# A change to a kernel

A Trainium2 kernel in raw Bass. Each change is traced through the code before it is run; then its result is given, and at the end why.

## The inputs

From the reference program:

~~~python
D_MODEL = 1024
BATCH = 1
SEQ = 1024
DEPTH = 2
CTX_LEN = 256
GRID_W = 64
N_MIXERS = 3
EPS = 1e-6
CONV_WIDTH = 31
HEAD_DIM = 64
N_Q_HEADS = D_MODEL // HEAD_DIM
N_KV_HEADS = N_Q_HEADS // 4
Q_PER_KV = N_Q_HEADS // N_KV_HEADS
WINDOW = 128
ATTN_BLOCK = 128
ROPE_BASE = 10000.0
GMLP_CHUNK = 128
GMLP_WIDTH = 2 * D_MODEL
GMLP_GROUP_DIM = 128
GMLP_GROUPS = GMLP_WIDTH // GMLP_GROUP_DIM
FFN_DIM = 2816
FFN_CONV_WIDTH = 3
kernel_name = "hybrid_interleaved_conv_swa_gmlp_dit"
_drawn_inputs = setup_inputs
def setup_inputs(seed: int = 0) -> dict:
    key = jax.random.key(seed)
    keys = jax.random.split(key, 32)
    ks = [keys[i] for i in range(32)]
    counter = [0]
    def nrm(shape, s):
        k = ks[counter[0]]
        counter[0] += 1
        return jax.random.normal(k, shape, jnp.float32) * s
    D = D_MODEL
    n_a = len(range(0, DEPTH, N_MIXERS))
    n_b = len(range(1, DEPTH, N_MIXERS))
    n_c = len(range(2, DEPTH, N_MIXERS))
    qkv_dim = (N_Q_HEADS + 2 * N_KV_HEADS) * HEAD_DIM
    return {
        "x": nrm((BATCH, SEQ, D), 1.0),
        "c": nrm((BATCH, D), 1.0),
        "ctx": nrm((BATCH, CTX_LEN, D), 1.0),
        "c_ctx": nrm((D,), 1.0),
        "ada_w": nrm((DEPTH, D, 6 * D), 0.5 * D ** -0.5),
        "ada_b": nrm((DEPTH, 6 * D), 0.02),
        "norm_g": 1.0 + nrm((DEPTH, 4, D), 0.02),
        "ffn_w_up": nrm((DEPTH, D, 2 * FFN_DIM), D ** -0.5),
        "ffn_conv_w": nrm((DEPTH, FFN_CONV_WIDTH, 2 * FFN_DIM), FFN_CONV_WIDTH ** -0.5),
        "ffn_conv_b": nrm((DEPTH, 2 * FFN_DIM), 0.02),
        "ffn_w_down": nrm((DEPTH, FFN_DIM, D), FFN_DIM ** -0.5),
        "cm_w_in": nrm((n_a, D, 2 * D), D ** -0.5),
        "cm_b_in": nrm((n_a, 2 * D), 0.02),
        "cm_dw_w": nrm((n_a, CONV_WIDTH, D), CONV_WIDTH ** -0.5),
        "cm_dw_b": nrm((n_a, D), 0.02),
        "cm_ln_g": 1.0 + nrm((n_a, D), 0.02),
        "cm_ln_b": nrm((n_a, D), 0.02),
        "cm_w_out": nrm((n_a, D, D), D ** -0.5),
        "cm_b_out": nrm((n_a, D), 0.02),
        "attn_w_qkv": nrm((n_b, D, qkv_dim), D ** -0.5),
        "attn_sink": nrm((n_b, N_Q_HEADS), 0.5),
        "attn_w_o": nrm((n_b, N_Q_HEADS * HEAD_DIM, D), D ** -0.5),
        "gm_w_in": nrm((n_c, D, 2 * GMLP_WIDTH), D ** -0.5),
        "gm_b_in": nrm((n_c, 2 * GMLP_WIDTH), 0.02),
        "gm_ln_g": 1.0 + nrm((n_c, GMLP_WIDTH), 0.02),
        "gm_ln_b": nrm((n_c, GMLP_WIDTH), 0.02),
        "gm_w_s": nrm((n_c, GMLP_GROUPS, GMLP_CHUNK, GMLP_CHUNK), GMLP_CHUNK ** -0.5),
        "gm_b_s": 1.0 + nrm((n_c, GMLP_GROUPS, GMLP_CHUNK), 0.02),
        "gm_w_out": nrm((n_c, GMLP_WIDTH, D), GMLP_WIDTH ** -0.5),
    }
def setup_inputs(seed=0):
    import zlib
    import numpy as np
    out = dict(_drawn_inputs(seed))
    spreads = {}
    factors = {'norm_g': 3.151,
     'ffn_conv_b': 5.347,
     'cm_b_in': 7.487,
     'cm_dw_b': 4.276,
     'cm_ln_g': 7.075,
     'cm_ln_b': 7.895,
     'cm_b_out': 4.562,
     'attn_sink': 64.0}
    for name, (base, spread) in spreads.items():
        noise = np.random.default_rng([zlib.crc32(name.encode()), seed]).standard_normal(out[name].shape)
        drawn = base * np.exp(spread * noise) if base else spread * noise
        out[name] = __import__('jax').numpy.asarray(drawn.astype(out[name].dtype))
    for name, factor in factors.items():
        out[name] = (out[name] * factor).astype(out[name].dtype)
    return out
~~~

## The kernel

This version passes the check below. Parts that the changes do not touch are left out, as marked.

~~~python
from contextlib import ExitStack
import numpy as np
import concourse.bass as bass
from concourse import mybir
ALU = mybir.AluOpType
ACT = mybir.ActivationFunctionType
F32 = mybir.dt.float32
F32R = mybir.dt.float32r
BF16 = mybir.dt.bfloat16
AX_X = mybir.AxisListType.X
ds = bass.ds
P = 128
D = 1024
KT = D // P
LAT, CTX = 1024, 256
TOK = LAT + CTX
FFN = 2816
FT = FFN // P
CW = 31
PAD = CW // 2
# ... lines 21 to 24 left out
BLK = 128
# ... lines 26 to 29 left out
N_MOD = 48
ADA_FIRST = 8
ADA_A, ADA_B, ADA_GAP, ADA_JOIN = 8, 24, 40, 42
GA, MIX, HALF, MIX1 = 660, 644, 640, 516
GB, MIXB = TOK - GA, TOK - MIX
ZA = PAD + MIX + PAD
ZB0 = MIX - PAD
ZC = LAT - ZB0 + PAD
ZB = ZC + CTX + PAD
# ... lines 39 to 46 left out
    at = 0
# ... lines 48 to 56 left out
def stream_units():
    at, out = 0, {}
# ... lines 59 to 64 left out
def plan():
    glu_a, glu_b = dict(t0=0, n=GA), dict(t0=GA, n=GB)
    mix_a, mix_b = dict(t0=0, n=MIX), dict(t0=MIX, n=MIXB)
    A, B = dict(t0=0, n=HALF), dict(t0=HALF, n=HALF)
    A1, B1, C1 = dict(t0=0, n=512), dict(t0=512, n=512), dict(t0=LAT, n=CTX)
    pre_gb = dict(kind="pre", layer=0, which=0, chunk=glu_b, w=GB, t="T", hosted=True)
    ln_a = dict(kind="ln", chunk=mix_a, hosted=True)
    ln_b = dict(kind="ln", chunk=mix_b, hosted=True, steps=6)
    join_b = dict(kind="join", layer=0, chunk=mix_b, w=HALF, t0=HALF, y="zB", sq=24, sums=21, updates=8, hosted=True)
# ... lines 74 to 80 stand in the diff
          dict(kind="glu", chunk=glu_b, pairs=8, units=[("glu", 0, 8)], ada=ADA_B, host=ln_a), ln_a,
          dict(kind="cm", chunk=mix_a, pairs=4, units=[("cm_out", 0, 4)], y="zA", sq=0, sums=0),
# ... lines 83 to 138 stand in the diff
    for x in ph:
        for name, _, n in x.get("units", []):
            if x["kind"] != "ffn":
# ... lines 142 to 148 left out
def backbone(nc, xT, wstream, adastream, vec, consts, bconsts, rope, out):
    ph, n_pairs, pair_tiles = plan()
    assert len(pair_tiles) == n_pairs
    with ExitStack() as ctx:
        at = [(nc.sbuf_base + 31) // 32 * 32]
# ... lines 154 to 158 left out
        def sb(name, shape, dt, offset):
            return nc.alloc_sbuf_tensor_at(name, shape, dt, offset=offset)
# ... lines 161 to 169 left out
        a_hi = sb("a_hi", [P, KT, GA], F32R, rX)
        a_lo = sb("a_lo", [P, KT, GA], F32R, rX + KT * GA * 4)
        ada_first = sb("ada_first", [P, ADA_FIRST, KT, 2 * P], F32, rX)
        assert 4 * ADA_FIRST * KT * 2 * P <= rAcc - rX
        zA = sb("zA", [P, KT, ZA], F32, rZA)
        zB = sb("zB", [P, KT, ZB], F32, rZB)
# ... lines 176 to 178 left out
        ug, uv, cg, cv = u_both[:, 0], u_both[:, 1], cgv[:, 0], cgv[:, 1]
# ... lines 180 to 182 left out
        T = sb("T", [P, KT, GA], F32, rT)
# ... lines 184 to 193 left out
        rB, rQ, rO, rR = rX + 42240, rX + 110976, rX + 94592, rX + 127360
        o32 = sb("o32", [P, KT, 512], F32, rO)
        rb = [sb(f"rb{j}", [P, 512], F32, rO + 8192 + 2048 * j) for j in range(2)]
# ... lines 197 to 202 stand in the diff
        rope_sb = sb("rope_sb", [P, 2, LAT], F32, rR)
        pT = sb("pT", [P, 5, QPK * BLK], F32, rR)
        wide = {"zA": zA, "zB": zB, "T": T, "y4": sb("y4", [P, KT, 516], F32, rB),
# ... lines 206 to 215 left out
        def wide_ap(name, w):
            if name == "T" and w == GB:
                return t_gb[:]
            return wide[name][:, :, 0:w]
        rms = sb("rms", [P, GA], F32, take(GA * 4))
# ... lines 221 to 223 left out
        mod = [sb(f"mod{l}", [P, 2, 48], F32, take(384)) for l in range(2)]
# ... lines 225 to 228 left out
        ones, ident, rot = (cst[:, i, :] for i in range(3))
        b_ident, mask_left, mask_right = (bcst[:, i, :] for i in range(3))
        PS = ctx.enter_context(nc.psum_tensor("PS", [P, 8, 512], F32))
        def sem(name):
            return ctx.enter_context(nc.semaphore(name))
        loaded = [sem(f"loaded{j}") for j in range(2)]
        hi_ready, lo_ready = sem("hi_ready"), sem("lo_ready")
        unit_done, evacuated = sem("unit_done"), sem("evacuated")
# ... lines 237 to 240 left out
        const_loaded, rope_loaded = sem("const_loaded"), sem("rope_loaded")
        h_loaded = [sem(f"h_loaded{n}") for n in range(2)]
        eps_set, pad_set = sem("eps_set"), sem("pad_set")
        norm_step = sem("norm_step")
        squared, summed, y_scaled, h_updated = sem("squared"), sem("summed"), sem("y_scaled"), sem("h_updated")
        in_normed, in_modulated, in_hi, in_lo = sem("in_normed"), sem("in_modulated"), sem("in_hi"), sem("in_lo")
# ... lines 247 to 250 left out
        zh_done, zl_done, y_added = sem("zh_done"), sem("zl_done"), sem("y_added")
        rot_done, rope_step = sem("rot_done"), sem("rope_step")
        k_hi, k_lo = sem("k_hi"), sem("k_lo")
        v_turned, v_stored = sem("v_turned"), sem("v_stored")
# ... lines 255 to 261 left out
        def above_zero(value):
            return not isinstance(value, int) or value > 0
# ... lines 264 to 284 left out
        def parted(ap2, w):
            return ap2.rearrange("p (a b) -> p a b", a=n_parts(w))
        def slot(j, w):
            a = n_parts(w)
            return PS[:, 2 * j:2 * j + a, 0:w // a]
# ... lines 290 to 301 left out
        def wide_rms(ap, w):
            return ap.unsqueeze(1).to_broadcast([P, KT, w])
        def two_rms(w):
            return rms[:, 0:w].unsqueeze(1).to_broadcast([P, 2, w])
        def conv_out(k):
            return zA[:, k, 0:MIX] if k < KT else zB[:, k - KT, 0:MIXB]
        def ring(x, k):
# ... lines 309 to 314 left out
            return acc[:, k % 2, 0:x.get("w", x["chunk"]["n"])]
        def ring_free(x, k):
            slots = dict(zA=8, zB=2, yA=4, yB=2, y4=8)[x["y"]]
# ... lines 318 to 323 stand in the diff
            if x["y"] == "yA":
                return t_wo[:, 2 * m:2 * m + 2]
            return (cgv if m % 2 == 0 else acc)[:, :, 0:HALF]
# ... lines 327 to 336 left out
        def _(sp):
# ... lines 338 to 385 left out
        def _(act):
            A = nc.scalar.activation
            def split(q, j):
                if isinstance(q, int) and q >= n_pairs:
                    return
                act.wait_ge(loaded[j], 16 * q + 16)
                if above_zero(2 * q + j - 1):
                    act.wait_ge(unit_done, 2 * q + j - 1)
                nt = tiles_of_pair(q)
                A(w_hi[:, j, 0:nt], raw[:, j, 0:nt], ACT.Copy).then_inc(hi_ready, 1)
# ... lines 396 to 400 left out
            def squares(x, src, t):
                if above_zero(x["s"]):
                    act.wait_ge(norm_step, x["s"])
                if above_zero(x["n"]):
                    act.wait_ge(in_lo, 4 * x["n"])
                A(t, src, ACT.Square).then_inc(norm_step, 1)
            def root(s, w, bank=4):
                act.wait_ge(norm_step, s)
                A(two(rms[:, 0:w], w), misc(w, bank), ACT.Sqrt, bias=eps_t[:]).then_inc(norm_step, 1)
            def chunk_of(x):
                return x["chunk"]["t0"], x.get("w", x["chunk"]["n"])
            def pre_squares(x):
                t0, w = chunk_of(x)
# ... lines 414 to 425 stand in the diff
                act.wait_ge(in_normed, 4 * n + m + 1)
                if m == 0:
                    act.wait_ge(mod_ready, 6 if layer else 2 + 2 * which)
                for k in range(2):
                    for o, width, cnd in segments(t0, w):
                        md = mod[layer][:, cnd, 24 * which:24 * which + 24]
                        f = 2 * m + k
                        last = A(tiles[:, k, o:o + width], tiles[:, k, o:o + width], ACT.Identity,
                                 scale=md[:, 8 + f:9 + f], bias=md[:, f:f + 1])
                last.then_inc(in_modulated, 1)
            def high_part(n, m, tiles):
                act.wait_ge(in_modulated, 4 * n + m + 1)
                A(a_hi[:, 2 * m:2 * m + 2, 0:tiles.shape[2]], tiles, ACT.Copy).then_inc(in_hi, 1)
            def pre_tiles(x, m, last_reader):
# ... lines 440 to 442 left out
                if m == 0 and above_zero(2 * last_reader):
                    act.wait_ge(unit_done, 2 * last_reader)
                high_part(x["n"], m, tiles)
            def post_squares(x):
                w = x["chunk"]["n"]
                if "after_ffn" in x:
                    act.wait_ge(y_added, x["d"])
                else:
                    act.wait_ge(evacuated, 2 * x["q"])
                squares(x, wide_ap(x["y"], w), wide_ap(x["t"], w))
            def store(x):
# ... lines 454 to 459 stand in the diff
                A(ring(x, k)[:, 0:x["w"]], h[:, k, x["t0"]:x["t0"] + x["w"]], ACT.Square).then_inc(squared, 1)
            def ln_silu(x, m):
                act.wait_ge(in_normed, 4 * x["n"] + m + 1)
# ... lines 463 to 465 left out
            def y_square(x, k):
                if above_zero(ring_free(x, k)):
                    act.wait_ge(summed, x["sums"] + ring_free(x, k))
                w = x["chunk"]["n"]
                A(ring(x, k)[:, 0:w], wide[x["y"]][:, k, 0:w], ACT.Square).then_inc(squared, 1)
            def cm_units(x):
                q0, w = x["q"], x["chunk"]["n"]
# ... lines 473 to 485 left out
            for x in ph:
# ... lines 487 to 537 left out
                        tiles = t_gb if host["kind"] == "pre" else t_mix
# ... lines 539 to 608 left out
                if kind == "ffn":
# ... lines 610 to 617 left out
                    for gi, (f0, nf) in enumerate(groups):
# ... lines 619 to 698 left out
                        def down(i, q=q, p=p, d=d, gi=gi, nf=nf):
                            q = q + i
                            for j in range(2):
# ... lines 702 to 720 left out
                                else:
# ... lines 722 to 725 left out
                                    dst = parted((ug, uv)[j][:, 0:n_out], n_out)
# ... lines 727 to 739 left out
                        if join and gi == end:
                            act.wait_ge(unit_done, 2 * x["inner"]["q"] + 8)
                            for m in range(4):
                                tiles = join_tiles(join, m)
                                modulate(join["n"], m, tiles, 0, 1, HALF)
                                high_part(join["n"], m, tiles)
# ... lines 746 to 793 stand in the diff
                        if above_zero(4 * (g - 3)):
                            act.wait_ge(scored, 4 * (g - 3))
                        if at_cut == 0:
                            act.wait_ge(norm_step, s)
                            act.wait_ge(rope_step, 3 * x["r"])
                            act.wait_ge(k_lo, x["k"])
                            act.wait_ge(unit_done, 2 * q0)
# ... lines 801 to 833 left out
        def _(dve):
            TT, TS, STT = nc.vector.tensor_tensor, nc.vector.tensor_scalar, nc.vector.scalar_tensor_tensor
            conv_at = [0]
            def split(q, j):
                if isinstance(q, int) and q >= n_pairs:
                    return
                dve.wait_ge(hi_ready, 2 * q + j + 1)
                nt = tiles_of_pair(q)
                TT(w_lo[:, j, 0:nt], raw[:, j, 0:nt], w_hi[:, j, 0:nt].bitcast(F32), ALU.subtract).then_inc(lo_ready, 1)
# ... lines 843 to 871 left out
            def sum_tiles(s, t):
                for i, n in enumerate((4, 2, 1)):
                    dve.wait_ge(norm_step, s + i)
                    TT(t[:, 0:n], t[:, 0:n], t[:, n:2 * n], ALU.add).then_inc(norm_step, 1)
            def invert(s, w):
                dve.wait_ge(norm_step, s)
                nc.vector.reciprocal(rms[:, 0:w], rms[:, 0:w]).then_inc(norm_step, 1)
# ... lines 879 to 900 left out
            def remainder(n, m, tiles):
                w = tiles.shape[2]
                dve.wait_ge(in_hi, 4 * n + m + 1)
                TT(a_lo[:, 2 * m:2 * m + 2, 0:w], tiles, a_hi[:, 2 * m:2 * m + 2, 0:w].bitcast(F32), ALU.subtract).then_inc(in_lo, 1)
            def pre_remainder(x, m):
                remainder(x["n"], m, wide_ap(x["t"], x["w"])[:, 2 * m:2 * m + 2])
            def post_scale(x):
                w = x["chunk"]["n"]
                y = wide_ap(x["y"], w)
                dve.wait_ge(norm_step, x["s"] + 7)
                TT(y, y, wide_rms(rms[:, 0:w], w), ALU.mult).then_inc(norm_step, 1)
            def post_update(x, first, last_k):
                t0, w = x["chunk"]["t0"], x["chunk"]["n"]
                y = wide_ap(x["y"], w)
                dve.wait_ge(norm_step, x["s"] + 8)
                for k in range(first, last_k):
                    for o, n, cnd in segments(t0, w):
                        hk = h[:, k, t0 + o:t0 + o + n]
                        at_gate = 24 * x["which"] + 16 + k
                        last = STT(hk, y[:, k, o:o + n], mod[x["layer"]][:, cnd, at_gate:at_gate + 1], hk, ALU.mult, ALU.add)
                if last_k == KT:
                    last.then_inc(norm_step, 1)
            def sum_square(sums, sq, k, total, tile):
                dve.wait_ge(squared, sq + k + 1)
                if k == 1:
                    TT(total, tile(0), tile(1), ALU.add).then_inc(summed, 1)
                if k > 1:
                    dve.wait_ge(summed, sums + k - 1)
                    TT(total, total, tile(k), ALU.add).then_inc(summed, 1)
            def cm_sum(x, k):
                w = x["chunk"]["n"]
                sum_square(x["sums"], x["sq"], k, rms[:, 0:w], lambda i: ring(x, i)[:, 0:w])
            def h_sum(x, k):
                sum_square(x["sums"] + 7, x["sq"] + 8, k, h_total(x), lambda i: ring(x, i)[:, 0:x["w"]])
            def join_scale(x, k):
                w = x["chunk"]["n"]
                y = wide[x["y"]][:, k, 0:w]
                dve.wait_ge(norm_step, x["s"] + 3)
                TT(y, y, rms[:, 0:w], ALU.mult).then_inc(y_scaled, 1)
            def join_update(x, k):
                t0, w = x["chunk"]["t0"], x["chunk"]["n"]
                y = wide[x["y"]][:, k, 0:w]
                dve.wait_ge(y_scaled, x["updates"] + k + 1)
                for o, n, cnd in segments(t0, w):
                    hk = h[:, k, t0 + o:t0 + o + n]
                    at_gate = 24 * x.get("which", 0) + 16 + k
                    last = STT(hk, y[:, o:o + n], mod[x["layer"]][:, cnd, at_gate:at_gate + 1], hk, ALU.mult, ALU.add)
                last.then_inc(h_updated, 1)
            def join_tail(x, q, begun=0):
                for m in range(begun, 5):
                    if m < 4:
                        dve.wait_ge(norm_step, x["s"] + 6)
                        if x["y"] == "zB" and m > 1:
                            dve.wait_ge(in_lo, 4 * x["n"] + m - 1)
                        TT(join_tiles(x, m), h[:, 2 * m:2 * m + 2, x["t0"]:x["t0"] + x["w"]], two_rms(x["w"]),
                           ALU.mult).then_inc(in_normed, 1)
                    if m:
# ... lines 958 to 963 stand in the diff
                y = wide[x["y"]]
                TT(y[:], y[:], wide_rms(rms[:, 0:w], w), ALU.mult).then_inc(norm_step, 1)
            def narrow_update(x, first, last_k):
                t0, w = x["chunk"]["t0"], x["chunk"]["n"]
                dve.wait_ge(norm_step, x["s"] + 4)
                for k in range(first, last_k):
                    hk = h[:, k, t0:t0 + w]
# ... lines 971 to 1039 left out
            for x in ph:
# ... lines 1041 to 1166 left out
                if kind == "ffn":
# ... lines 1168 to 1177 left out
                    for gi, (f0, nf) in enumerate(groups):
# ... lines 1179 to 1310 left out
                        q += 4
                        if gi:
                            d += KT
# ... lines 1314 to 1359 stand in the diff
                        dve.wait_ge(qs_cut, at_cut + 1)
                        cb, kv = g % 16 // 4 * BLK, g % 4
                        sh = part // 2 * 64
                        dh = sh if part % 2 == 0 else 64 - sh
                        heads = slice(4 * kv + part // 2, 4 * kv + 4, 2)
                        STT(qs_lo[dh:dh + 64, heads, :], qh[g // 16][sh:sh + 64, 2 * kv:2 * kv + 2, cb:cb + BLK], HD ** -0.5,
                            qs_hi[sh:sh + 64, heads, :].bitcast(F32), ALU.mult, ALU.subtract).then_inc(qs_ready, 1)
# ... lines 1367 to 1407 left out
        def _(pe):
# ... lines 1409 to 1430 left out
            def average(s, t0_ap, w, bank=4):
                pe.wait_ge(norm_step, s)
                ones_product(t0_ap, w, bank, True, True).then_inc(norm_step, 1)
            def average_summed(sums, total, w, bank=4):
                pe.wait_ge(summed, sums)
                ones_product(total, w, bank, True, True).then_inc(norm_step, 1)
# ... lines 1437 to 1457 left out
            for x in ph:
# ... lines 1459 to 1538 left out
                if kind == "ffn":
# ... lines 1540 to 1546 left out
                    for gi, (f0, nf) in enumerate(groups):
# ... lines 1548 to 1572 left out
                        def down(i, q=q, p=p, nf=nf, n=ch["n"], gi=gi):
                            for j in range(2):
                                if first_of(i) and j == 0:
                                    pe.wait_ge(zl_done, p - 1)
                                mid = {}
# ... lines 1578 to 1580 left out
                                    mid[4] = sums_of_squares
                                if join and gi == end and 2 * i + j == 6:
                                    mid[1] = sums_of_h
                                unit(q + i, j, z_hi, z_lo, n, nf, mid)
# ... lines 1585 to 1611 stand in the diff
                        kv, head = g % 4, 4 * (g % 4) + hh
                        tiles, masks = attn_keys(g // 4)
                        wt = len(tiles)
                        pe.wait_ge(qs_ready, 4 * g + 4)
                        pe.wait_ge(k_lo, x["k"])
# ... lines 1617 to 1620 left out
                        for c0, c1, src in pieces:
# ... lines 1622 to 1624 left out
                            keys = ks[:, kv, src:src + m]
# ... lines 1626 to 1682 left out
    rope = np.stack([np.cos(ang), np.sin(ang)], axis=1).astype(np.float32)
# ... lines 1684 to 1696 left out
        units = []
# ... lines 1698 to 1703 left out
    units = tiles_of(x["cm_w_in"][0], [f for i in range(8) for f in (i, 8 + i)])
# ... lines 1705 to 1724 left out
    consts, masks, rope = shape_constants()
# ... lines 1726 to 1735 left out
~~~

## The check

Each version is built for the chip and then run in the instruction-level simulator with its race detector on. The run must end, and the outputs must be finite and agree with the reference within bounds. A version can fail by a data race, a semaphore race, a deadlock, NaN or inf, wrong values, a read of memory that it has not written, or a refusal by the build. The simulator fills memory that was never written with NaN and refuses most reads of bytes that still belong to an earlier tile.

## Change 1, to the kernel above

~~~diff
--- before.py
+++ after.py
@@ -74,7 +74,9 @@
     cm_b = dict(kind="cm", chunk=mix_b, y="zB", sq=24, sums=21, hosted=True)
     post_a = dict(kind="post", layer=0, which=1, chunk=A, y="zA", t="zB", hosted=True, after_ffn=True)
     pre_a1 = dict(kind="pre", layer=1, which=0, chunk=A1, w=512, t="zA", hosted=True)
-    post_b = dict(kind="post", layer=0, which=1, chunk=B, y="zB", t="zA", hosted=True, after_ffn=True)
+    post_b0 = dict(kind="post0", chunk=B, y="zB", sq=40, sums=35, updates=16, hosted=True)
+    pre_b1 = dict(kind="pre1", chunk=B1, sq=48, sums=42, hosted=True)
+    pre_c1 = dict(kind="pre1", chunk=C1, sq=56, sums=49, hosted=True)
     n0, n1 = sum(ffn_pairs(0)), sum(ffn_pairs(1))
     ph = [dict(kind="pre", layer=0, which=0, chunk=glu_a, w=GA, t="T", first=True),
           dict(kind="glu", chunk=glu_a, pairs=8, units=[("glu", 0, 8)], ada=ADA_A, host=pre_gb), pre_gb,
@@ -83,56 +85,56 @@
           dict(kind="join", layer=0, chunk=mix_a, w=MIX, t0=0, y="zA", sq=0, sums=0, updates=0),
           dict(kind="ffn", layer=0, chunk=A, w=MIX, pairs=n0 + 4, y="zA", inner=cm_b, ln=ln_b, join=join_b, begun=True,
                units=[("ffn0", 0, n0 - 4), ("cm_out", 0, 4), ("ffn0", n0 - 4, 4)]), ln_b, join_b, post_a,
-          dict(kind="ffn", layer=0, chunk=B, w=HALF, pairs=n0, y="zB", units=[("ffn0", 0, n0)], head=post_a, tail=pre_a1, begun=True),
-          pre_a1, post_b,
-          dict(kind="qkv", chunk=A1, pairs=6, order=[2, 3, 4, 5, 0, 1], head=post_b)]
-    for c, n in ((C1, 2), (B1, 6)):
-        ph += [dict(kind="pre", layer=1, which=0, chunk=c, w=c["n"], t="o32"),
-               dict(kind="qkv", chunk=c, pairs=n, order=list(range(n)))]
+          dict(kind="ffn", layer=0, chunk=B, w=HALF, pairs=n0, y="zB", units=[("ffn0", 0, n0)], head=post_a, tail=pre_a1, last=post_b0,
+               begun=True),
+          pre_a1, post_b0, pre_b1, pre_c1,
+          dict(kind="qkv", pairs=14, parts=[(A1, [2, 3, 4, 5, 0, 1]), (B1, [0, 1, 2, 3, 4, 5]), (C1, [0, 1])],
+               post=post_b0, pres=[pre_a1, pre_b1, pre_c1])]
     mix_a1, mix_b1 = dict(t0=0, n=MIX1), dict(t0=MIX1, n=LAT - MIX1)
-    post_b = dict(kind="post", layer=1, which=0, chunk=mix_b1, y="yB", sq=56, sums=49, narrow=True, hosted=True, steps=5)
+    post_b = dict(kind="post", layer=1, which=0, chunk=mix_b1, y="yB", sq=80, sums=70, narrow=True, hosted=True, steps=5)
     ph += [dict(kind="attn"),
            dict(kind="wo", layer=1, units=[("w_o", 0, 4), ("w_o", 0, 4)], pairs=8, chunk=mix_a1, y="yA", w=MIX1, t0=0,
-                sq=40, sums=35, updates=16)]
+                sq=64, sums=56, updates=32)]
     pre_b = dict(kind="pre", layer=1, which=1, chunk=B1, w=512, t="t4", hosted=True)
     post_a = dict(kind="post", layer=1, which=1, chunk=A1, y="y4", t="t4", store=True, hosted=True, after_ffn=True)
-    last = dict(kind="last", layer=1, which=1, chunk=B1, y="y4", sq=64, sums=56, updates=24)
+    last = dict(kind="last", layer=1, which=1, chunk=B1, y="y4", sq=88, sums=77, updates=40)
     ph += [post_b, dict(kind="ffn", layer=1, chunk=A1, w=516, pairs=n1, y="y4", units=[("ffn1", 0, n1)], head=post_b, tail=pre_b,
                         begun=True), pre_b, post_a,
            dict(kind="ffn", layer=1, chunk=B1, w=512, pairs=n1, y="y4", units=[("ffn1", 0, n1)], head=post_a, last=last), last]
-    steps = dict(pre=7, post=9, ln=13, join=6, wo=6, last=3)
+    steps = dict(pre=7, post=9, ln=13, join=6, wo=6, last=3, post0=6, pre1=3)
     at = dict(q=0, s=0, n=0, p=0, d=0, g=0, r=0, k=0, v=0)
     released = [None, None]
     for x in ph:
         x.update(at)
         at["q"] += x.get("pairs", 0)
         at["s"] += x.get("steps", steps.get(x["kind"], 0))
-        at["n"] += x["kind"] in ("pre", "ln", "join", "wo")
+        at["n"] += x["kind"] in ("pre", "ln", "join", "wo", "pre1")
         if x["kind"] == "ffn":
             at["p"] += FT
             at["d"] += KT * (len(GROUPS[x["layer"]]) - 1)
         if x["kind"] == "glu":
             at["g"] += 8
         if x["kind"] == "qkv":
-            x["units"] = [("qkv", o, 1) for o in x["order"]]
+            x["units"] = [("qkv", o, 1) for _, order in x["parts"] for o in order]
             x["list"] = []
-            for n in range(2 * x["pairs"]):
-                at_unit = 2 * x["order"][n // 2] + n % 2
-                kind = "kvqqqq"[at_unit // 2]
-                latent = x["chunk"]["t0"] < LAT
-                u = dict(kind=kind, tile=at_unit % 2 if at_unit < 4 else at_unit - 4, roped=latent and kind != "v",
-                         r=at["r"], k=at["k"], v=at["v"], free=released[n % 2])
-                if u["roped"]:
-                    at["r"] += 1
-                    released[n % 2] = ("rope", 3 * at["r"])
-                if kind == "k":
-                    at["k"] += 1
-                    if not u["roped"]:
-                        released[n % 2] = ("k_lo", at["k"])
-                if kind == "v":
-                    at["v"] += 1
-                    released[n % 2] = ("v_turned", at["v"])
-                x["list"].append(u)
+            for part, (chunk, order) in enumerate(x["parts"]):
+                for n in range(2 * len(order)):
+                    at_unit = 2 * order[n // 2] + n % 2
+                    kind = "kvqqqq"[at_unit // 2]
+                    u = dict(kind=kind, tile=at_unit % 2 if at_unit < 4 else at_unit - 4, roped=chunk["t0"] < LAT and kind != "v",
+                             r=at["r"], k=at["k"], v=at["v"], free=released[n % 2], t0=chunk["t0"], w=chunk["n"],
+                             fresh=x["pres"][part]["n"] if n == 0 else None)
+                    if u["roped"]:
+                        at["r"] += 1
+                        released[n % 2] = ("rope", 3 * at["r"])
+                    if kind == "k":
+                        at["k"] += 1
+                        if not u["roped"]:
+                            released[n % 2] = ("k_lo", at["k"])
+                    if kind == "v":
+                        at["v"] += 1
+                        released[n % 2] = ("v_turned", at["v"])
+                    x["list"].append(u)
         if "inner" in x:
             x["inner"].update(q=x["q"] + n0 - 4, n=x["n"] + 1)
     tiles = []
@@ -197,6 +199,7 @@
         tb = [sb(f"tb{j}", [P, 512], F32, rO + 12288 + 2048 * j) for j in range(2)]
         qh = [sb("qA", [P, KT, 512], F32, rQ), sb("qB", [P, KT, 512], F32, rB)]
         o_out = [o32, qh[0]]
+        o_low = sb("o_low", [P, KT, CTX], F32, rO)
         ks = sb("ks", [P, NKV, TOK], F32R, rB + 16384)
         v_sb = sb("v_sb", [P, TOK // BLK, NKV * HD], F32, rB + 16384 + 20480)
         assert rB + 16384 + 20480 + 10240 <= rO
@@ -318,6 +321,12 @@
             return max(1, k - slots) if k >= slots else 0
         def h_total(x):
             return t_wo[:, 7] if x["y"] == "yA" else cg[:, 0:HALF]
+        def pre1_tiles(x, m):
+            return (qh[1] if x["chunk"]["t0"] < LAT else o_low)[:, 2 * m:2 * m + 2]
+        def pre1_ring(x, k):
+            return qh[1][:, k] if x["chunk"]["t0"] < LAT else qh[1][:, 4 + k // 2, k % 2 * CTX:(k % 2 + 1) * CTX]
+        def pre1_total(x):
+            return ug[:, 0:x["chunk"]["n"]]
         def join_tiles(x, m):
             if x["y"] == "zA":
                 return t_mix[:, 2 * m:2 * m + 2]
@@ -414,12 +423,6 @@
                 t, hs = wide_ap(x["t"], w), h[:, :, t0:t0 + w]
                 if x["layer"] == 0 and x["which"] == 0:
                     act.wait_ge(h_loaded[t0 > 0], 16)
-                if x["t"] == "o32" and x["r"]:
-                    act.wait_ge(rope_step, 3 * x["r"])
-                if above_zero(x["k"]):
-                    act.wait_ge(k_lo, x["k"])
-                if above_zero(x["v"]):
-                    act.wait_ge(v_stored, x["v"])
                 squares(x, hs, t)
             def modulate(n, m, tiles, layer, which, t0):
                 w = tiles.shape[2]
@@ -454,6 +457,10 @@
                 t0, w = chunk_of(x)
                 act.wait_ge(norm_step, x["s"] + 9)
                 act.dma_start(out[:, :, t0:t0 + w], h[:, :, t0:t0 + w]).then_inc(stored, 16)
+            def pre1_square(x, k, updates):
+                t0, w = x["chunk"]["t0"], x["chunk"]["n"]
+                act.wait_ge(h_updated, updates + k + 1)
+                A(pre1_ring(x, k), h[:, k, t0:t0 + w], ACT.Square).then_inc(squared, 1)
             def h_square(x, k):
                 act.wait_ge(h_updated, x["updates"] + k + 1)
                 act.wait_ge(summed, x["sums"] + 7 + ring_free(x, k))
@@ -746,48 +753,69 @@
                                 if m == 1:
                                     split(q, 1)
                 if kind == "qkv":
-                    w, t0 = ch["n"], ch["t0"]
-                    head = x.get("head")
-                    if head:
-                        act.wait_ge(y_added, x["d"])
-                        act.dma_start(rope_sb[:], rope).then_inc(rope_loaded, 16)
-                    for i in range(x["pairs"]):
-                        q = q0 + i
-                        for j in range(2):
-                            u = x["list"][2 * i + j]
+                    post, (pre_a1, pre_b1, pre_c1) = x["post"], x["pres"]
+                    def key_or_value_out(u, at_unit):
+                        j, t0, w, g = at_unit % 2, u["t0"], u["w"], 2 * u["tile"]
+                        if u["kind"] == "k":
+                            if u["roped"]:
+                                act.wait_ge(rope_step, 3 * u["r"] + 3)
+                            else:
+                                act.wait_ge(evacuated, 2 * q0 + at_unit + 1)
+                            src = tb[j] if u["roped"] else rb[j]
+                            A(ks[0:64, g, t0:t0 + w], src[0:64, 0:w], ACT.Copy)
+                            A(ks[64:128, g + 1, t0:t0 + w], src[64:128, 0:w], ACT.Copy)
+                            A(ks[0:64, g + 1, t0:t0 + w], src[64:128, 0:w], ACT.Copy).then_inc(k_hi, 1)
+                        if u["kind"] == "v":
+                            act.wait_ge(v_turned, u["v"] + 1)
+                            A(v_sb[:, t0 // BLK:(t0 + w) // BLK, u["tile"] * P:(u["tile"] + 1) * P],
+                              PS[:, 6 + j, 0:w].rearrange("p (a b) -> p a b", b=P), ACT.Copy).then_inc(v_stored, 1)
+                    for t in range(30):
+                        q, j = q0 + t // 2, t % 2
+                        if t < 28 and t not in (12, 24):
                             split(q + j, 1 - j)
-                            if head and i == 0 and j == 0:
-                                post_squares(head)
-                            if head and i == 1 and j == 0:
-                                root(head["s"] + 5, head["chunk"]["n"], 6)
-                            if head and i == 4 and j == 0:
-                                act.wait_ge(norm_step, s)
-                            if u["free"] and u["free"][0] == "rope":
-                                act.wait_ge(rope_step, u["free"][1])
-                            if u["free"] and u["free"][0] == "k_lo":
-                                act.wait_ge(k_lo, u["free"][1])
-                            if u["free"] and u["free"][0] == "v_turned":
-                                act.wait_ge(v_turned, u["free"][1])
-                            if i == 0 and j == 0 and not head:
-                                act.wait_ge(norm_step, s)
-                            act.wait_ge(unit_done, 2 * q + j + 1)
-                            A(parted(rb[j][:, 0:w], w), slot(j, w), ACT.Copy).then_inc(evacuated, 1)
-                        for j in range(2):
-                            u = x["list"][2 * i + j]
-                            g = 2 * u["tile"]
-                            if u["kind"] == "k":
-                                if u["roped"]:
-                                    act.wait_ge(rope_step, 3 * u["r"] + 3)
-                                else:
-                                    act.wait_ge(evacuated, 2 * q + j + 1)
-                                src = tb[j] if u["roped"] else rb[j]
-                                A(ks[0:64, g, t0:t0 + w], src[0:64, 0:w], ACT.Copy)
-                                A(ks[64:128, g + 1, t0:t0 + w], src[64:128, 0:w], ACT.Copy)
-                                A(ks[0:64, g + 1, t0:t0 + w], src[64:128, 0:w], ACT.Copy).then_inc(k_hi, 1)
-                            if u["kind"] == "v":
-                                act.wait_ge(v_turned, u["v"] + 1)
-                                A(v_sb[:, t0 // BLK:(t0 + w) // BLK, u["tile"] * P:(u["tile"] + 1) * P],
-                                  PS[:, 6 + j, 0:w].rearrange("p (a b) -> p a b", b=P), ACT.Copy).then_inc(v_stored, 1)
+                        if t == 0:
+                            act.wait_ge(y_added, x["d"])
+                            act.dma_start(rope_sb[:], rope).then_inc(rope_loaded, 16)
+                            y_square(post, 7)
+                            root(post["s"] + 1, HALF, 6)
+                        if t in (3, 4, 5):
+                            for k in range((0, 2, 6)[t - 3], (2, 6, KT)[t - 3]):
+                                pre1_square(pre_b1, k, post["updates"])
+                        if t == 7:
+                            root(pre_b1["s"] + 1, 512, 6)
+                        if t in (9, 10):
+                            for m in range(2 * (t - 9), 2 * (t - 8)):
+                                modulate(pre_b1["n"], m, pre1_tiles(pre_b1, m), 1, 0, 512)
+                        if t in (14, 15):
+                            act.wait_ge(in_lo, 4 * pre_b1["n"] + 4)
+                            for k in range(4 * (t - 14), 4 * (t - 13)):
+                                pre1_square(pre_c1, k, post["updates"] + 8)
+                        if t == 18:
+                            root(pre_c1["s"] + 1, CTX, 6)
+                        if t in (21, 22):
+                            for m in range(2 * (t - 21), 2 * (t - 20)):
+                                modulate(pre_c1["n"], m, pre1_tiles(pre_c1, m), 1, 0, LAT)
+                        if t >= 2:
+                            key_or_value_out(x["list"][t - 2], t - 2)
+                        if t >= 28:
+                            continue
+                        u = x["list"][t]
+                        if u["free"] and u["free"][0] == "rope":
+                            act.wait_ge(rope_step, u["free"][1])
+                        if u["free"] and u["free"][0] == "k_lo":
+                            act.wait_ge(k_lo, u["free"][1])
+                        if u["free"] and u["free"][0] == "v_turned":
+                            act.wait_ge(v_turned, u["free"][1])
+                        act.wait_ge(unit_done, 2 * q0 + t + 1)
+                        nxt = {11: pre_b1, 23: pre_c1}.get(t)
+                        if nxt:
+                            high_part(nxt["n"], 0, pre1_tiles(nxt, 0))
+                        A(rb[j][:, 0:u["w"]], slot(j, u["w"])[:, 0], ACT.Copy).then_inc(evacuated, 1)
+                        if nxt:
+                            high_part(nxt["n"], 1, pre1_tiles(nxt, 1))
+                            split(q + 1, 1)
+                            for m in (2, 3):
+                                high_part(nxt["n"], m, pre1_tiles(nxt, m))
                 if kind == "attn":
                     def cut(at_cut):
                         g, part = at_cut // 4, at_cut % 4
@@ -958,6 +986,30 @@
                         remainder(x["n"], m - 1, join_tiles(x, m - 1))
                     if m == 2:
                         split(q, 1)
+            def post0_scale(x, first, last_k):
+                y = wide[x["y"]]
+                dve.wait_ge(norm_step, x["s"] + 3)
+                TT(y[:, first:last_k, 0:LAT - HALF], y[:, first:last_k, 0:LAT - HALF],
+                   rms[:, 0:LAT - HALF].unsqueeze(1).to_broadcast([P, last_k - first, LAT - HALF]), ALU.mult).then_inc(norm_step, 1)
+            def post0_scale_context(x):
+                TT(o_low[:], wide[x["y"]][:, :, LAT - HALF:HALF], wide_rms(rms[:, LAT - HALF:HALF], CTX), ALU.mult).then_inc(norm_step, 1)
+            def post0_update(x, first, last_k):
+                for k in range(first, last_k):
+                    dve.wait_ge(norm_step, x["s"] + 4 + k // 4)
+                    hk = h[:, k, HALF:LAT]
+                    STT(hk, wide[x["y"]][:, k, 0:LAT - HALF], mod[0][:, 0, 40 + k:41 + k], hk, ALU.mult, ALU.add).then_inc(h_updated, 1)
+            def post0_update_context(x, first, last_k):
+                dve.wait_ge(norm_step, x["s"] + 6)
+                for k in range(first, last_k):
+                    hk = h[:, k, LAT:TOK]
+                    STT(hk, o_low[:, k], mod[0][:, 1, 40 + k:41 + k], hk, ALU.mult, ALU.add).then_inc(h_updated, 1)
+            def pre1_sum(x, first, last_k):
+                for k in range(first, last_k):
+                    sum_square(x["sums"], x["sq"], k, pre1_total(x), lambda i: pre1_ring(x, i))
+            def pre1_normed(x, m):
+                t0, w = x["chunk"]["t0"], x["chunk"]["n"]
+                dve.wait_ge(norm_step, x["s"] + 3)
+                TT(pre1_tiles(x, m), h[:, 2 * m:2 * m + 2, t0:t0 + w], two_rms(w), ALU.mult).then_inc(in_normed, 1)
             def narrow_scale(x):
                 w = x["chunk"]["n"]
                 dve.wait_ge(norm_step, x["s"] + 3)
@@ -1314,46 +1366,90 @@
                         if join and gi == end:
                             join_tail(join, q)
                 if kind == "qkv":
-                    w, t0 = ch["n"], ch["t0"]
-                    head = x.get("head")
-                    if head:
-                        dve.wait_ge(rope_loaded, 16)
-                    for i in range(x["pairs"]):
-                        q = q0 + i
-                        for j in range(2):
+                    post, (pre_a1, pre_b1, pre_c1) = x["post"], x["pres"]
+                    def rope_first(at_unit):
+                        u, j = x["list"][at_unit], at_unit % 2
+                        if not u["roped"]:
+                            return
+                        t0, w = u["t0"], u["w"]
+                        keys = u["k"] - (at_unit > 0 and x["list"][at_unit - 1]["kind"] == "k")
+                        dve.wait_ge(evacuated, 2 * q0 + at_unit + 1)
+                        if above_zero(keys):
+                            dve.wait_ge(k_hi, keys)
+                            dve.wait_ge(k_lo, keys)
+                        if above_zero(3 * u["r"]):
+                            dve.wait_ge(rope_step, 3 * u["r"])
+                        TT(tb[j][:, 0:w], rb[j][:, 0:w], rope_sb[:, 0, t0:t0 + w], ALU.mult).then_inc(rope_step, 1)
+                    def rope_last(at_unit):
+                        u, j = x["list"][at_unit], at_unit % 2
+                        if not u["roped"]:
+                            return
+                        t0, w, r3 = u["t0"], u["w"], 3 * u["r"]
+                        dve.wait_ge(rot_done, u["r"] + 1)
+                        dve.wait_ge(rope_step, r3 + 1)
+                        TT(rb[j][:, 0:w], PS[:, 4 + j, 0:w], rope_sb[:, 1, t0:t0 + w], ALU.mult).then_inc(rope_step, 1)
+                        dve.wait_ge(rope_step, r3 + 2)
+                        dst = tb[j][:, 0:w] if u["kind"] == "k" else qh[t0 // 512][:, u["tile"], 0:w]
+                        TT(dst, tb[j][:, 0:w], rb[j][:, 0:w], ALU.add).then_inc(rope_step, 1)
+                    def key_low(at_unit):
+                        u, j = x["list"][at_unit], at_unit % 2
+                        if u["kind"] != "k":
+                            return
+                        t0, w, g = u["t0"], u["w"], 2 * u["tile"]
+                        dve.wait_ge(k_hi, u["k"] + 1)
+                        src = tb[j] if u["roped"] else rb[j]
+                        TT(ks[64:128, g, t0:t0 + w], src[0:64, 0:w], ks[0:64, g, t0:t0 + w].bitcast(F32), ALU.subtract)
+                        TT(ks[64:128, g + 1, t0:t0 + w], src[64:128, 0:w], ks[64:128, g + 1, t0:t0 + w].bitcast(F32),
+                           ALU.subtract).then_inc(k_lo, 1)
+                    cm_sum(post, 6)
+                    cm_sum(post, 7)
+                    dve.wait_ge(rope_loaded, 16)
+                    for t in range(30):
+                        q, j = q0 + t // 2, t % 2
+                        nxt = {12: pre_b1, 24: pre_c1}.get(t)
+                        if nxt:
+                            for m in range(4):
+                                remainder(nxt["n"], m, pre1_tiles(nxt, m))
+                                if m == 1:
+                                    split(q, 1)
+                        if t >= 2:
+                            rope_last(t - 2)
+                        if 1 <= t <= 28:
+                            rope_first(t - 1)
+                        if t < 28 and not nxt:
                             split(q + j, 1 - j)
-                        for j in range(2):
-                            u = x["list"][2 * i + j]
-                            g = 2 * u["tile"]
-                            r3 = 3 * u["r"]
-                            if u["roped"]:
-                                dve.wait_ge(evacuated, 2 * q + j + 1)
-                                if above_zero(u["k"]):
-                                    dve.wait_ge(k_hi, u["k"])
-                                    dve.wait_ge(k_lo, u["k"])
-                                if above_zero(r3):
-                                    dve.wait_ge(rope_step, r3)
-                                TT(tb[j][:, 0:w], rb[j][:, 0:w], rope_sb[:, 0, t0:t0 + w], ALU.mult).then_inc(rope_step, 1)
-                                dve.wait_ge(rot_done, u["r"] + 1)
-                                dve.wait_ge(rope_step, r3 + 1)
-                                TT(rb[j][:, 0:w], PS[:, 4 + j, 0:w], rope_sb[:, 1, t0:t0 + w], ALU.mult).then_inc(rope_step, 1)
-                                dve.wait_ge(rope_step, r3 + 2)
-                                dst = tb[j][:, 0:w] if u["kind"] == "k" else qh[t0 // 512][:, u["tile"], 0:w]
-                                TT(dst, tb[j][:, 0:w], rb[j][:, 0:w], ALU.add).then_inc(rope_step, 1)
-                            if u["kind"] == "k":
-                                dve.wait_ge(k_hi, u["k"] + 1)
-                                src = tb[j] if u["roped"] else rb[j]
-                                TT(ks[64:128, g, t0:t0 + w], src[0:64, 0:w], ks[0:64, g, t0:t0 + w].bitcast(F32), ALU.subtract)
-                                TT(ks[64:128, g + 1, t0:t0 + w], src[64:128, 0:w], ks[64:128, g + 1, t0:t0 + w].bitcast(F32),
-                                   ALU.subtract).then_inc(k_lo, 1)
-                        if head and i == 0:
-                            sum_tiles(head["s"] + 1, wide_ap(head["t"], head["chunk"]["n"]))
-                        if head and i == 1:
-                            invert(head["s"] + 6, head["chunk"]["n"])
-                        if head and i == 2:
-                            post_scale(head)
-                        if head and i == 3:
-                            post_update(head, 0, KT)
+                        if t == 1:
+                            invert(post["s"] + 2, HALF)
+                            post0_scale(post, 0, 4)
+                        if t == 2:
+                            post0_scale(post, 4, 8)
+                            post0_update(post, 0, 2)
+                        if t == 3:
+                            post0_update(post, 2, 6)
+                        if t == 4:
+                            post0_update(post, 6, 8)
+                            pre1_sum(pre_b1, 1, 3)
+                        if t == 5:
+                            pre1_sum(pre_b1, 3, 6)
+                        if t == 6:
+                            pre1_sum(pre_b1, 6, 8)
+                            post0_scale_context(post)
+                        if t == 7:
+                            invert(pre_b1["s"] + 2, 512)
+                        if t in (8, 9):
+                            for m in range(2 * (t - 8), 2 * (t - 7)):
+                                pre1_normed(pre_b1, m)
+                        if t in (13, 14):
+                            post0_update_context(post, 4 * (t - 13), 4 * (t - 12))
+                        if t in (15, 16):
+                            pre1_sum(pre_c1, 1 if t == 15 else 4, 4 if t == 15 else 8)
+                        if t == 19:
+                            invert(pre_c1["s"] + 2, CTX)
+                        if t == 20:
+                            for m in range(4):
+                                pre1_normed(pre_c1, m)
+                        if t >= 2:
+                            key_low(t - 2)
                 if kind == "attn":
                     def cut(at_cut):
                         g, part = at_cut // 4, at_cut % 4
@@ -1585,27 +1681,36 @@
                         repeat_or_unroll(pe, 4, down, ln)
                         q += 4
                 if kind == "qkv":
-                    w, t0 = ch["n"], ch["t0"]
-                    head = x.get("head")
-                    for i in range(x["pairs"]):
-                        q = q0 + i
-                        if head and i == 1:
-                            average(head["s"] + 4, wide_ap(head["t"], head["chunk"]["n"])[:, 0], head["chunk"]["n"], 6)
-                        for j in range(2):
-                            unit(q, j, a_hi, a_lo, w, KT, fresh=None if i or j else x["n"] - 1)
-                        for j in range(2):
-                            u = x["list"][2 * i + j]
-                            pe.wait_ge(evacuated, 2 * q + j + 1)
-                            if u["roped"]:
-                                if above_zero(3 * (u["r"] - 1)):
-                                    pe.wait_ge(rope_step, 3 * (u["r"] - 1))
-                                MM(PS[:, 4 + j, 0:w], rot, rb[j][:, 0:w], start=True, stop=True).then_inc(rot_done, 1)
-                            if u["kind"] == "v":
-                                if above_zero(u["v"] - 1):
-                                    pe.wait_ge(v_stored, u["v"] - 1)
-                                for b in range(w // BLK):
-                                    last = nc.tensor.transpose(PS[:, 6 + j, b * BLK:(b + 1) * BLK], rb[j][:, b * BLK:(b + 1) * BLK], ident)
-                                last.then_inc(v_turned, 1)
+                    post, (pre_a1, pre_b1, pre_c1) = x["post"], x["pres"]
+                    def post_average():
+                        average_summed(post["sums"] + 7, rms[:, 0:HALF], HALF, 6)
+                    def b1_average():
+                        average_summed(pre_b1["sums"] + 7, pre1_total(pre_b1), 512, 6)
+                    def c1_average():
+                        pe.wait_ge(v_stored, 4)
+                        average_summed(pre_c1["sums"] + 7, pre1_total(pre_c1), CTX, 6)
+                    def turned_or_rotated(at_unit):
+                        u, j = x["list"][at_unit], at_unit % 2
+                        w = u["w"]
+                        pe.wait_ge(evacuated, 2 * q0 + at_unit + 1)
+                        if u["roped"]:
+                            if above_zero(3 * (u["r"] - 1)):
+                                pe.wait_ge(rope_step, 3 * (u["r"] - 1))
+                            MM(PS[:, 4 + j, 0:w], rot, rb[j][:, 0:w], start=True, stop=True).then_inc(rot_done, 1)
+                        if u["kind"] == "v":
+                            pe.wait_ge(norm_step, (pre_c1 if u["t0"] == LAT else pre_b1)["s"] + 2)
+                            if above_zero(u["v"] - 1):
+                                pe.wait_ge(v_stored, u["v"] - 1)
+                            for b in range(w // BLK):
+                                last = nc.tensor.transpose(PS[:, 6 + j, b * BLK:(b + 1) * BLK], rb[j][:, b * BLK:(b + 1) * BLK], ident)
+                            last.then_inc(v_turned, 1)
+                    for t in range(29):
+                        if t < 28:
+                            u = x["list"][t]
+                            mid = {0: {5: post_average}, 7: {3: b1_average}, 18: {3: c1_average}}.get(t, {})
+                            unit(q0 + t // 2, t % 2, a_hi, a_lo, u["w"], KT, mid, u["fresh"])
+                        if t:
+                            turned_or_rotated(t - 1)
                 if kind == "attn":
                     def scores(n):
                         g, hh = n // QPK, n % QPK
~~~

### Trace

1. Hunks in order.
   - Plan: `post_b` becomes `post0` plus two `pre1` phases. The three qkv phases become one of 14 pairs. The `sq`, `sums`, `updates` and `steps` constants move.
   - Allocation: `o_low` is added at `rO`, aliasing `o32`.
   - Helpers: `pre1_tiles`, `pre1_ring` and `pre1_total` use qB, `o_low` and `ug`.
   - ACT: three waits leave `pre_squares`, `pre1_square` is added, and the qkv loop runs t = 0..29.
   - DVE: `post0_*` and `pre1_*` helpers are added, and rope is split into `rope_first` and `rope_last`.
   - PE: the averages ride inside units 0, 7 and 18 on bank 6. V transposes gain a `norm_step` wait.

2. Shared counters.
   - `squared`: post 40..48, b1 48..56, c1 56..64, wo takes 16 to 80, `post_b` 8 to 88.
   - `summed`: 35, 42, 49, 56, then 14 to 70, then 77.
   - `h_updated`: 16 plus 8 latent plus 8 context is 32, and wo adds 8 for 40.
   - Every printed constant agrees. `n` counts `pre1` but not `post0`, so a1, b1 and c1 take consecutive n.

3. `norm_step` with post at s. The average gives s+1, root s+2, invert s+3, the two latent scales s+4 and s+5, and the context scale s+6. `post0_update` waits `s+4+k//4`: k=0 waits s+4 and k=7 waits s+5, each after the scale of its half. b1 starts at s+6 and c1 at s+9; each takes average, root, invert.

4. Can two increments of `norm_step` cross? `b1_average` waits only for `summed` 49. DVE posts that value in `pre1_sum(pre_b1, 6, 8)`, just before `post0_scale_context(post)`, so PE's and DVE's increments are unordered. The next wait is `root(pre_b1["s"] + 1...)` at s+7, which needs both. `post0_update_context` waits s+6, but DVE has already passed `invert` at s+8. No wait can pass on the wrong increment. This also closes `rms`: root overwrites `rms[0:512]` only after the context scale has read it.

5. PSUM banks 6 and 7. The post root reads both at width 640. `b1_average` needs `summed` 49, behind DVE's invert, hence after that root. V units are 10, 11, 14, 15, 26, 27. The first four wait b1's `s+2`, the last two c1's. `c1_average` waits `v_stored` 4, so units 14 and 15 have been copied out of PSUM first. `v_stored >= v-1` frees each transpose bank.

6. Early lockstep.
   - ACT t=0 splits, then `y_square(post, 7)` waits `summed` 40. DVE gives 41 and 42 from `cm_sum`, PE averages inside unit 0, and root follows.
   - DVE t=1 needs evacuation 0, which follows that root.
   - ACT t=3 squares k=0,1 and needs `h_updated` 18, from DVE t=2. ACT t=4 needs 22, from DVE t=3. ACT t=5 needs 24, from DVE t=4, which needs evacuation 3 and ACT's t=4 split.
   - DVE t=6 completes the sums, and PE unit 7 averages. ACT t=7 roots, DVE t=7 inverts, DVE t=8 normalises, ACT t=9 modulates. No cycle.

7. Middle lockstep at t=11 and t=12. ACT waits `unit_done` 2q0+12, so unit 11 has finished reading `a_hi` before `high_part`. ACT's `split(q + 1, 1)` is `split(q0+6, 1)`, the one skipped at t=12. DVE at t=12 does the same `split(q, 1)` after remainders 0 and 1. PE unit 12 uses `fresh` = b1's n. The t=23/24 case repeats this with q0+12.

8. Later trips. ACT t=14 waits `in_lo` for b1, then squares context k=0..3, needing `h_updated` 28 from DVE t=13. k=4..7 need 32 from DVE t=14. DVE t=16 ends the sums and PE unit 18 averages; its `v_stored` 4 comes from ACT t=17, before ACT's root at t=18. Unit 26's evacuation waits `k_lo` 5 from DVE's `key_low(24)`, whose `k_hi` 5 ACT issues first at t=26. Closed.

9. qB reuse. Ring tiles are written at t=3..5 and summed by t=6. Normalised tiles come at t=8 and are read by the high parts and remainders. Context squares go to tiles 4..7 after `in_lo`. Query tile 0 of B1 is written at DVE t=18 and tile 4 at t=22, both after sums ending at t=16. `o_low` takes 8·256·4 = 8192 bytes, ending exactly where `rb[0]` starts.

10. ks and v_sb against `zB`: the addresses of `zB` are left out. The first key write, ACT t=10, follows root at s+7, which covers the last `zB` read. The addresses of `ug` and `acc` are also left out, so overlap of `ug` with `o_low` cannot be tested.

11. Rope pipeline. Unit 9 has `keys` = 1-1 = 0; its `tb[1]` has no earlier key. Unit 12 waits `k_hi` and `k_lo` 2; unit 13 waits 2; unit 16 waits 4. Rotation r reuses bank 4+j after `rope_step` 3(r-1), beyond step 3(r-2)+2 of the bank's previous reader. `released` guards each `rb[j]` by parity. The Trainium skill states that a same-engine read-after-write on VectorE is unsafe without a semaphore; the reads of scaled `zB`, `o_low`, `tb` and the running total each have a wait. `h` is reread after the square, average and root chain.

12. Removed waits in `pre_squares`. They guarded `o32` and qkv reuse by the removed B1 and C1 phases. Remaining layer-1 pre phases use `zA`, or `t4` after attention, whose start waits `rope_step`, `k_lo` and `unit_done`.

13. `last=post_b0` together with `tail=pre_a1` relies on left-out ffn lines for squares 0..6, sums 1..5 and the order in which `rms` is used. Nothing printed contradicts it: DVE resumes at 6 and ACT at 7. The riskiest new access is the context scale against root's write of `rms`, closed by root's wait at s+7. The forecast is a pass, with residual risk in the hidden ffn and layout lines.

Verdict before the run: it passes the check (chance of passing: 75 in 100).

### Result

The version deadlocked.

~~~text
DeadlockException: Deadlock detected!
simulate(): machine quiescent with 17 timeline(s) still parked — deadlock:
  core 0 I-10138: parked on SemWait { wait: SyncWait { sync_type: semaphore, id: 126, ant_name: Some("y_scaled"), wait_mode: sem_ge_imm, wait_value: Some(33), wait_reg: None }, receive_overhead_ns: 7 }
  core 0 I-24208: parked on SemWait { wait: SyncWait { sync_type: semaphore, id: 103, ant_name: Some("lo_ready"), wait_mode: sem_ge_imm, wait_value: Some(240), wait_reg: None }, receive_overhead_ns: 12 }
  core 0 I-27439: parked on SemWait { wait: SyncWait { sync_type: semaphore, id: 96, ant_name: Some("barrier_Pool_Activation_PE_DVE_SP_gather"), wait_mode: sem_ge_imm, wait_value: Some(4), wait_reg: None }, receive_overhead_ns: 8 }
[cut]
~~~

## Trying a fix

The message parks I-10138 on `y_scaled` at 33; the printed line with that wait is `dve.wait_ge(y_scaled, x["updates"] + k + 1)` in `join_update`. For `wo` the change sets `updates=32`, so k=0 asks for 33. That base counts `h_updated`: 16 from two joins plus 16 from `post0_update` and `post0_update_context`. In printed code only `join_scale` raises `y_scaled`, so it holds 16 before `wo` and at most 24 within it. The waits on `lo_ready` 240 and the gather barrier likely follow; the list is cut. `last` repeats the slip: 40+1 against 24. `h_square` needs the new base for `h_updated`, so `updates` must stay. A repair must give the `y_scaled` wait its own base, 16 lower in layer 1; this one line serves both phases.

~~~diff
--- before.py
+++ after.py
@@ -969,5 +969,5 @@
                 t0, w = x["chunk"]["t0"], x["chunk"]["n"]
                 y = wide[x["y"]][:, k, 0:w]
-                dve.wait_ge(y_scaled, x["updates"] + k + 1)
+                dve.wait_ge(y_scaled, x["updates"] - 16 * x["layer"] + k + 1)
                 for o, n, cnd in segments(t0, w):
                     hk = h[:, k, t0 + o:t0 + o + n]
~~~

Layer 0 keeps bases 0 and 8; `wo` waits for 17 to 24 and `last`, if it scales through `join_scale`, for 25 to 32, each following its own scale. The `h_updated` waits keep 32 and 40. The risk is a left-out `y_scaled` wait, or a fault after `wo` that the deadlock hid. The unordered `norm_step` increments of `b1_average` and the context scale also remain, but the run went past them without a report. A pass is likely. Chance of passing: 84 in 100.

The patched version passed the check.

The run confirms the cure: `wo` and the rest finish with all the overlap kept, though nothing was run on a chip. The lower base adds no order. "`last` repeats the slip" rests on left-out calls, which no run tested alone. "A repair must give the `y_scaled` wait its own base" is too strong: raising `y_scaled` by 16 beside `post0` would also align the counts. A separate plan key beside `updates` would avoid the `16 * x["layer"]` constant.

## Why change 1 failed

A count base fits a wait only if, with the wait's own offset added, it names the increment of the waited semaphore that the wait is for, or a later one that follows it and does not itself depend on this wait. The rule comes from the code's arithmetic. Before the change, the joining phases raised `h_updated` and `y_scaled` together, 8 each, so one `updates` key suited both. A chip would hang too: the hang page of the Trainium skill lists unsatisfiable semaphore waits as a cause.

The trace in hindsight. Step 2 went wrong. It recounted `h_updated` and closed with "Every printed constant agrees." That treated `updates` as a base for `h_updated` alone. `join_update` is printed and uses the same key for `y_scaled`, which no step mentions. Checking what `post0_scale` and `post0_scale_context` increment, `norm_step` in both, would have shown the two counts parting.

Step 13 carried the miss into its forecast of a pass: it put the remaining risk on left-out ffn and layout lines, although the deciding lines were printed. Its sentence "Nothing printed contradicts it" concerns how the ffn hosts `post_b0` and `pre_a1`, and neither run refutes it. The lockstep steps 6 to 8 stay within qkv and do not bear on this later deadlock. The unordered `norm_step` increments of step 4 also stand in the patched version, which passed.

To carry over. When a change raises a count base kept in the plan, find every wait that reads that base and recount each semaphore separately, especially where a new phase increments one of two semaphores that used to advance together.
